# A change to a kernel

A Trainium2 kernel in raw Bass. Each change is traced through the code before it is run; then its result is given, and at the end why.

## The inputs

From the reference program:

~~~python
D_MODEL = 1024
BATCH = 1
SEQ = 512
DEPTH = 2
CHUNK = 64
N_MIXERS = 2
FOX_HEADS = 8
FOX_HEAD_DIM = D_MODEL // FOX_HEADS
Q_BLOCK = 128
RET_HEADS = 4
RET_QK_DIM = D_MODEL // RET_HEADS
RET_V_DIM = 2 * D_MODEL // RET_HEADS
D_FF = -(-8 * D_MODEL // (3 * 256)) * 256
ROPE_BASE = 10000.0
EPS = 1e-6
N_FOX_LAYERS = (DEPTH + 1) // 2
N_RET_LAYERS = DEPTH // 2
N_NSA_LAYERS = (DEPTH + N_MIXERS - 1) // N_MIXERS
N_DIFF_LAYERS = DEPTH // N_MIXERS
REL_BUCKETS = 32
REL_MAX_DIST = 128
N_BIAS_MAPS = 16
NSA_HEADS = 16
NSA_GROUPS = 4
NSA_HPG = NSA_HEADS // NSA_GROUPS
NSA_HEAD_DIM = D_MODEL // NSA_HEADS
NSA_WIDTH = NSA_HEADS * NSA_HEAD_DIM
NSA_KV = NSA_GROUPS * NSA_HEAD_DIM
CMP_BLOCK = 32
CMP_STRIDE = 16
CMP_HIDDEN = 2 * NSA_HEAD_DIM
SEL_BLOCK = 64
SEL_TOPK = 8
WINDOW = 512
NSA_QBLOCK = 64
NSA_SPLIT_SIZES = [NSA_WIDTH] + [NSA_KV] * 6 + [3 * NSA_HEADS, NSA_WIDTH]
NSA_IN = sum(NSA_SPLIT_SIZES)
DIFF_HEADS = 8
DIFF_HALF = D_MODEL // (2 * DIFF_HEADS)
def setup_inputs(seed=0):
    out = dict(first_inputs(seed))
    for name, value in second_inputs(seed + 1).items():
        if name != "x":
            out[name + "_2"] = value
    return out
def setup_inputs(seed=0):
    import zlib
    import numpy as np
    out = dict(_drawn_inputs(seed))
    spreads = {}
    factors = {}
    for name, (base, spread) in spreads.items():
        noise = np.random.default_rng([zlib.crc32(name.encode()), seed]).standard_normal(out[name].shape)
        drawn = base * np.exp(spread * noise) if base else spread * noise
        out[name] = __import__('jax').numpy.asarray(drawn.astype(out[name].dtype))
    for name, factor in factors.items():
        out[name] = (out[name] * factor).astype(out[name].dtype)
    return out
~~~

## The kernel

This version passes the check below. Parts that the changes do not touch are left out, as marked.

~~~python
import math
from contextlib import ExitStack
import numpy as np
import concourse.bass as bass
from concourse import mybir
F32 = mybir.dt.float32
F32R = mybir.dt.float32r
ACT = mybir.ActivationFunctionType
ALU = mybir.AluOpType
AX = mybir.AxisListType
S = 512
D = 1024
# ... lines 13 to 18 left out
RAW_SLOTS, HL_SLOTS = 4, 5
# ... lines 20 to 52 left out
FFG = [(0, 256)] + [(256 + g * 512, 512) for g in range(5)]
SEVENS = (1, 2, 3, 4)
STEPS = (("X", "A11"), ("Y", "S2"), ("W", "S1"), ("X", "A12"), ("Y", "S3"), ("W", "S4"), ("Z", "A22"))
# ... lines 56 to 58 left out
QUADS = ("B11", "B12", "B22", "B21")
# ... lines 60 to 62 left out
UNIT = ("B11", "T1", "T2", "B21", "T3", "B22", "T4")
UNIT_AFTER = {0: (("T1", 0),), 1: (("T1", 1),), 3: (("T2", 0), ("T2", 1)), 4: (("T3", 0),), 5: (("T3", 1),), 6: (("T4", 0),), 7: (("T4", 1),)}
UNIT_STEPS = (("X", "A11"), ("Z", "S1"), ("Y", "S2"), ("X", "A12"), ("Y", "S3"), ("W", "S4"), ("Z", "A22"))
UNIT_BANKS = {"X": (0, 1), "Z": (2, 3), "Y": (4, 5), "W": (6, 7)}
PAIRED_BANKS = (0, 1, 4, 5), (2, 3, 6, 7)
UNIT_PARTS = {"C11": (0, 0), "C12": (0, 1), "C21": (1, 0), "C22": (1, 1)}
def weight_chunks():
    loads, chunks, turn = [], [], [0]
    def slot():
        turn[0] += 1
        return (turn[0] - 1) % RAW_SLOTS
# ... lines 74 to 85 stand in the diff
            for c in range(2):
                chunks.append((2, 512, where[c], form, (n, c)))
    def seven(name, r0, rows, halves):
        first, n = len(loads), len(chunks)
        where = {q: first + k for k, q in enumerate(QUADS)}
# ... lines 91 to 93 left out
        for form in SEVEN:
# ... lines 95 to 99 left out
    def ffn(i):
        def gate_up(g):
            c0, n = FFG[g]
            block8(f"ffi{i}", (c0, n))
            block8(f"ffi{i}", (FF + c0, n))
        def down(g):
            c0, n = FFG[g]
# ... lines 107 to 119 left out
    for b in (0, 2, 1, 3, 5):
        block8("fox", (b * 512, 512))
# ... lines 122 to 131 stand in the diff
                plain("reto", r0, 2, ((half * 512, 512),))
    ffn(1)
# ... lines 134 to 144 left out
        block8("diff", (b * 512, 512))
    block8("diffo", (0, 512))
# ... lines 147 to 152 stand in the diff
DIFF_STEPS = 33
TAIL_PARTS = range(16 * len(DIFF_FILL) - 3, 16 * len(DIFF_FILL))
POST_BANKS = [6, 7, 4, 5]
CMP_BANK = 2
# ... lines 157 to 165 left out
        self.bank = {}
# ... lines 167 to 171 left out
    def up(self, name, *keys, step=1):
        v = self.count.get(name, 0) + step
        self.count[name] = v
        for key in keys:
            self.value[name, key] = v
        self.newest[name.split("_")[0]] = (name, v)
        return self.sem(name), step
    def at(self, name, key):
        if self.counting:
            return self.sem(name), 0
        return self.sem(name), self.value[name, key]
# ... lines 183 to 194 left out
        self.do, self.met = engine, {}
        self.use = self.split = self.held = self.flip = 0
        self.free = {b: [] for b in range(8)}
        self.formed = None
        self.unit = [None, None]
        self.x = [None] * 4
    def wait_ge(self, sem, value):
        if value and self.met.get(id(sem), 0) < value:
            self.met[id(sem)] = value
            self.do.wait_ge(sem, value)
# ... lines 205 to 207 left out
def stage_begins(lane, T, before):
    for engine in ("pe", "act", "dve", "pool"):
        lane.wait_ge(*T.end(engine, before))
class Memory:
    pass
def memory(nc, ctx, I, C, out, scratch, kept):
    M = Memory()
    M.I, M.C, M.scratch = I, C, scratch
    M.kept = kept.rearrange("(t p) n -> p t n", p=128)
    M.x_rows = I["x"][0].rearrange("(t p) n -> p t n", p=128)
    M.out_rows = out[0].rearrange("(t p) n -> p t n", p=128)
    M.W = {
        "fox": I["fox_w_in"][0], "foxo": I["fox_w_out"][0], "ret": I["ret_w_in"][0], "reto": I["ret_w_out"][0],
        "ffi0": I["ffn_w_in"][0], "ffi1": I["ffn_w_in"][1], "ffo0": I["ffn_w_out"][0], "ffo1": I["ffn_w_out"][1],
        "nsa": I["nsa_w_in_2"][0], "nsao": I["nsa_w_out_2"][0], "diff": I["diff_w_in_2"][0], "diffo": I["diff_w_out_2"][0],
    }
    n = [0]
    def sb(stack, name, shape, dt=F32):
        n[0] += 1
        return stack.enter_context(nc.sbuf_tensor(f"{name}_{n[0]}", shape, dt))
    M.bank = [ctx.enter_context(nc.psum_tensor(f"bank{i}", [128, 512], F32)) for i in range(8)]
# ... lines 229 to 233 left out
    M.X = sb(ctx, "x", [128, 4, D])
    M.HTh, M.HTl = sb(ctx, "hTh", [128, 8, S], F32R), sb(ctx, "hTl", [128, 8, S], F32R)
    M.ident = sb(ctx, "ident", [128, 128])
    M.xn = [sb(ctx, "xn", [128, D]) for _ in range(2)]
    M.raw = [sb(ctx, "raw", [128, 1024])[:, :] for _ in range(RAW_SLOTS)]
    M.hl = [(sb(ctx, "wh", [128, 1024], F32R), sb(ctx, "wl", [128, 1024], F32R)) for _ in range(HL_SLOTS)]
    M.smalls = sb(ctx, "smalls", [128, CELLS, 4])
    M.spare = [M.xn[k // 2][:, k % 2 * S:k % 2 * S + S] for k in range(4)]
    def norm_rows(stack, junk=512):
        return sb(stack, "gain", [128, D]), sb(stack, "junk", [128, junk]), sb(stack, "cells", [128, 4, 8])
    M.norm = {}
    with ExitStack() as stack:
        M.norm["n0"] = norm_rows(stack)
        M.factors, M.minus_half, M.nought = sb(stack, "factors", [1, D]), sb(stack, "minus", [1, 128]), sb(stack, "nought", [128, S])
    with ExitStack() as stack:
        f = M.fox = Memory()
        f.qT, f.kT, f.V = sb(stack, "qT", [128, 8, S]), sb(stack, "kT", [128, 8, S]), sb(stack, "V", [128, 4, D])
# ... lines 251 to 263 left out
        f.kept, f.form = [sb(stack, "kept", [128, 2, S]) for _ in range(2)], sb(stack, "form", [128, 1024])
        return f
    with ExitStack() as stack:
        M.ffn = [ffn()]
# ... lines 268 to 271 left out
    with ExitStack() as stack:
        r = M.ret = Memory()
        r.V = sb(stack, "Vr", [128, 4, 2048])
        with ExitStack() as sub:
            r.tmp = [sb(sub, "tmp", [128, 2, S]) for _ in range(2)]
        r.s = forms | {"S4": (sb(stack, "rsh", [128, 4, 256], F32R), sb(stack, "rsl", [128, 4, 256], F32R))}
        r.bst, r.mv, r.cell = sb(stack, "bst", [128, 16, 6]), sb(stack, "mv", [128, 16, 2]), sb(stack, "vcell", [128, 5, 16])
        with ExitStack() as sub:
            r.qk = [sb(sub, "qr", [128, 8, S]), sb(sub, "kr", [128, 8, S])]
            pT0 = sb(sub, "pTr", [128, 4, S])
# ... lines 282 to 293 stand in the diff
        M.form = M.ffn[1].form
        M.gained = [x[:, k:k + 2, :].rearrange("p k c -> p (k c)") for x in (M.ffn[1].sg, M.ffn[1].pr) for k in (0, 2)]
# ... lines 296 to 321 left out
            M.Y = [sb(stack, "Y", [128, 4, D])]
# ... lines 323 to 325 left out
        d.qT, d.kT, d.V, d.Z = (sb(stack, "qd", [128, 8, S]), sb(stack, "kd", [128, 8, S]), sb(stack, "vd", [128, 4, D]),
                                sb(stack, "zd", [128, 8, S]))
# ... lines 328 to 337 left out
        M.Y.append(sb(stack, "Y", [128, 4, D]))
# ... lines 339 to 345 left out
def form_buffer(M, where, name):
# ... lines 347 to 353 stand in the diff
    nk, width, where, form, _ = CHUNKS[n]
    if form is None:
        return M.raw[LOADS[where][5]][:, 0:nk * width]
    if is_unit(n):
        return unit_buffer(M, n, SUMS[form][0] if form in SUMS else form)
    return form_buffer(M, where, SUMS[form][0] if form in SUMS else form)[:, 0:nk * width]
def chunk_loaded(T, n):
    _, _, where, form, first = CHUNKS[n]
    if form in SUMS:
# ... lines 363 to 389 left out
def load_chunk(lane, T, M, n):
    name, r0, nk, cols, _, slot = LOADS[n]
# ... lines 392 to 394 left out
    for c0, k in cols:
        src = M.W[name][r0:r0 + nk * 128, c0:c0 + k].rearrange("(t p) n -> p t n", p=128)
        lane.do.dma_start(view[:, :, a:a + k], src).then_inc(*T.up(f"raw{slot}", n, step=16))
        a += k
def sp_program(sp, T, M):
    at, up = T.at, T.up
    def load_x(t):
# ... lines 402 to 409 stand in the diff
            sp.wait_ge(*at("dve_lo", last))
            if CHUNKS[last][3] is not None:
                sp.wait_ge(*at("dve_form", (CHUNKS[last][4], "T3")))
        load_chunk(sp, T, M, n)
    sp.do.dma_start(M.X[:, 0, 0:512], M.x_rows[:, 0, 0:512]).then_inc(*up("xleft", "x", step=16))
    sp.do.dma_start(M.X[:, 0, 512:1024], M.x_rows[:, 0, 512:1024]).then_inc(*up("x0", "x", step=16))
    sp.do.dma_start(M.factors[:, :], M.I["norm_mix"][0:1, :]).then_inc(*up("ldn0", "row", step=16))
# ... lines 417 to 440 left out
    for half in range(2):
# ... lines 442 to 461 left out
    at, up, I = T.at, T.up, M.I
# ... lines 463 to 496 left out
    at, up, f = T.at, T.up, M.fox
# ... lines 498 to 512 left out
    at, up, b = T.at, T.up, M.bias
# ... lines 514 to 522 left out
def pool_ret(pool, T, M):
    at, up, r = T.at, T.up, M.ret
# ... lines 525 to 531 left out
    for half in range(2):
        for w in range(2):
            for f in (0, 2):
                n, tb = half * 4 + f, r.tmp[c % 2]
                pool.wait_ge(*at("dve_rope", (w, n + 1, "sin")))
                pool.do.tensor_tensor(r.qk[w][:, n, :], r.qk[w][:, n, :], tb[:, 1, :], ALU.subtract).then_inc(*up("pool_rope", (w, n)))
                pool.wait_ge(*at("dve_rope", (w, n + 1, "cos")))
                pool.do.tensor_tensor(r.qk[w][:, n + 1, :], r.qk[w][:, n + 1, :], tb[:, 0, :], ALU.add).then_inc(
                    *up("pool_rope", (w, n + 1), ("pair", c)))
                c += 1
        if half == 0:
# ... lines 543 to 549 stand in the diff
def quarter(x, k, s):
    return x[:, 4 * k:4 * k + 4, 256 * s:256 * s + 256]
def pool_forms(pool, T, M):
    at, up = T.at, T.up
    def step(form, n, a, b, op):
        pool.do.tensor_tensor(M.ret.sum[form], a, b, op).then_inc(*up("pool_s", (form, n)))
        pool.wait_ge(*at("pool_s", (form, n)))
    def h(k, s):
        return quarter(M.HTh, k, s).bitcast(F32)
    def l(k, s):
        return quarter(M.HTl, k, s).bitcast(F32)
    for k in range(0, 8, 4):
        for name, key in turned("n2")(k, None):
            pool.wait_ge(*at(name, key))
    s1, s2, s3, s4 = (M.ret.sum[f] for f in ("S1", "S2", "S3", "S4"))
    step("S1", 0, h(0, 1), h(1, 1), ALU.add)
    step("S1", 1, s1, l(0, 1), ALU.add)
    step("S1", 2, s1, l(1, 1), ALU.add)
# ... lines 568 to 581 stand in the diff
    k, s = {"A11": (0, 0), "A12": (1, 0), "A22": (1, 1), "S3": (0, 1)}[form]
    return quarter(M.HTh, k, s), quarter(M.HTl, k, s)
def pool_nsa(pool, T, M):
    at, up, a, I = T.at, T.up, M.nsa, M.I
# ... lines 586 to 591 left out
    pool.do.dma_start(M.kept, M.X[:, :, :]).then_inc(*up("stx", "kept", step=16))
    def load_bt(h):
        src = bass.AP(tensor=M.scratch.tensor, offset=M.scratch.offset + h * 1024 + 384, ap=[[1, 128], [1, 512]])
# ... lines 595 to 598 left out
    def load_w1(n):
        src = I[f"nsa_cmp_w1_{n}_2"][0].rearrange("(t p) n -> p t n", p=128)
# ... lines 601 to 658 left out
def pool_diff(pool, T, M):
    at, up, d, I = T.at, T.up, M.diff, M.I
# ... lines 661 to 665 left out
    def load_bt(h):
        for m in range(2):
            k = 2 * h + m
            src = bass.AP(tensor=M.scratch.tensor, offset=M.scratch.offset + k * 1024 + 384, ap=[[1, 128], [1, 512]])
# ... lines 670 to 689 left out
    for part, cells in enumerate(OCELLS):
# ... lines 691 to 698 left out
    for name, key in pe.free[b]:
# ... lines 700 to 703 left out
def pe_product(pe, T, M, tag, mode, rows, operand, ready, width, freed, late=None, ahead_of_last=None, banks=None):
# ... lines 705 to 745 left out
    T.bank[tag] = [b]
# ... lines 747 to 750 left out
        for name, key in ready(k, None):
# ... lines 752 to 756 left out
    pe.free[b] = freed(0)
def pe_by_tile(pe, T, M, tags, operand, ready, freed, late=None, closes=None, mode="T", turn_at=3):
# ... lines 759 to 799 left out
    for j, (where, form) in enumerate(STEPS):
# ... lines 801 to 820 left out
def pe_unit(pe, T, M, u, turn):
    at = T.at
    for j, (where, form) in enumerate(UNIT_STEPS):
        n = pe.use
        pe.use += 2
        h, l = ret_form(M, form)
        if form[0] == "S":
            pe.wait_ge(*at("act_rs", form))
            pe.wait_ge(*at("dve_rs", form))
# ... lines 830 to 840 stand in the diff
                pe_bank(pe, T, b)
            elif where in ("X", "Z"):
                pe.wait_ge(*at("act_seed", (u, "Y" if where == "X" else "Z", r)))
            else:
                pe.wait_ge(*at("act_seed", (u, "Y" if j == 2 else "W", r)))
            for c in range(2):
                wh, wl, nk = chunk_views(M, n + c)
                pe_weights(pe, T, n + c)
                for k in range(nk):
                    x, y = h[:, c * nk + k, cols], l[:, c * nk + k, cols]
                    for q, (a, w) in enumerate([(x, wh), (x, wl), (y, wh)]):
                        end = c == 1 and k == nk - 1 and q == 2
                        i = pe.do.matmul(M.bank[b][:, :], a, w[:, k, :], start=j < 2 and c == 0 and k == 0 and q == 0, stop=end,
                                         skip_group_check=True)
                if r == 1 or c == 1:
                    i.then_inc(*T.up("pe_product", *[("ret unit", u, j, r)] * c, *[("chunk", n + c)] * r))
def seven_form(f, g, form):
    a, b = f.ah[g % 2], f.al[g % 2]
    if form in f.s:
# ... lines 860 to 874 left out
    for half in range(2):
# ... lines 876 to 906 left out
    for half in range(2):
# ... lines 908 to 914 left out
        pe.free[bi] = [("act_ht", (norm, t, half)), ("dve_ht", (norm, t, half))]
def dve_frees(name, tag):
    return lambda o: [(name, (tag, o))]
def pe_busy(pe, T, M, times):
    pe.wait_ge(*T.at("dve_half", "nought"))
    for _ in range(times):
# ... lines 921 to 927 left out
        pe.free[b] = [("act_gain", c)]
# ... lines 929 to 941 left out
    at, up, f, h_ = T.at, T.up, M.fox, halves(M)
    ready = turned("n0")
# ... lines 944 to 963 left out
        pe.free[b] = [("dve_max", ("fox", n))]
# ... lines 965 to 971 left out
        pe.free[b] = [("act_pt", ("fox", n))]
# ... lines 973 to 1006 left out
def pe_ffn(pe, T, M, i, late, closes):
    at, up, f, ready, h_ = T.at, T.up, M.ffn[i], turned(late[0]), halves(M)
# ... lines 1009 to 1046 left out
def pe_ret(pe, T, M):
    at, up, r, h_ = T.at, T.up, M.ret, halves(M)
    ready = turned("n2")
    pe.flip ^= 1
    pe_by_tile(pe, T, M, ["ret v0"], h_, ready, lambda tag, o: [("act_out", (tag, o))], late=("n2", {2: (3,)}),
               turn_at=2)
    for half in range(2):
# ... lines 1054 to 1061 stand in the diff
            pe_bank(pe, T, j)
            for w in range(2):
# ... lines 1064 to 1068 left out
            i.then_inc(*up("pe_score", ("ret", h, j)))
            pe.free[j] = [("dve_decay", (h, j))]
    scores(0)
    for h in range(4):
        if h < 3:
            scores(h + 1)
# ... lines 1075 to 1081 stand in the diff
                                 start=j == 0, stop=j == i)
            t.then_inc(*up("pe_pv", ("ret", h, i)))
            pe.free[b] = [("act_y", (h, i))]
    T.note("pe", "ret attention")
    def turn(g):
        banks = T.bank["ret turn", g] = PAIRED_BANKS[g == 2]
        for t in range(4):
            b = banks[t]
            pe_bank(pe, T, b)
            pe.wait_ge(*at("dve_gated", (g, t)))
# ... lines 1092 to 1094 left out
            i.then_inc(*up("pe_turned", ("ret", g, t)))
            pe.free[b] = [("act_ht", ("ret", g, t)), ("dve_ht", ("ret", g, t))]
    def out_group(g):
# ... lines 1098 to 1103 left out
        if g == 3:
            pe_by_tile(pe, T, M, tags, operand, y_ready, lambda tag, o: [("dve_x", (tag, o))], closes=("n3", {1: (0,), 2: (1,), 3: (2,)}))
# ... lines 1106 to 1112 stand in the diff
    out_group(0)
    turn(1)
# ... lines 1115 to 1120 left out
def pe_nsa(pe, T, M):
    at, up, a, h_ = T.at, T.up, M.nsa, halves(M)
    ready = turned("n4")
# ... lines 1124 to 1132 left out
    pe.free[b] = [("dve_pe", 1)]
# ... lines 1134 to 1146 left out
        pe.free[b] = [("act_hid", w)]
# ... lines 1148 to 1157 left out
    pe.free[b] = [("dve_gate", "copy")]
# ... lines 1159 to 1164 left out
    pe.free[b] = [("act_kcmp", "hi"), ("dve_kcmp", "lo")]
# ... lines 1166 to 1171 left out
    pe.free[b] = [("dve_vcmp", "values")]
    pe.flip = 1
# ... lines 1174 to 1185 left out
        pe.free[CMP_BANK] = [("dve_cmp", (2 * t + par, 3, "max")) for par in range(2)]
# ... lines 1187 to 1196 left out
        qs, pe.free[b] = slice(i * 128, i * 128 + 128), [("dve_max", ("nsa", n))]
# ... lines 1198 to 1213 left out
        pe.free[b] = [("dve_pt" if nsa_dve(n) else "act_pt", ("nsa", n))]
# ... lines 1215 to 1267 left out
    at, up, d, h_ = T.at, T.up, M.diff, halves(M)
    ready = turned("n5")
# ... lines 1270 to 1276 left out
    pe.free[b] = [("dve_sub", "subln")]
# ... lines 1278 to 1286 left out
        T.bank[tag] = [6, 7, 6, 7]
# ... lines 1288 to 1325 left out
        pe.free[b] = [("act_pt", ("diff", n))]
# ... lines 1327 to 1348 left out
        pe.free[b] = [("dve_pr", k)]
# ... lines 1350 to 1397 left out
    pe.flip = 0
# ... lines 1399 to 1402 left out
def act_split(act, T, M):
    n = act.split
    if n == len(CHUNKS):
        return
    act.split += 1
    src = chunk_source(M, n)
    act.wait_ge(*chunk_loaded(T, n))
    if n >= HL_SLOTS:
        act.wait_ge(*T.at("pe_product", ("chunk", n - HL_SLOTS)))
    nk, width = CHUNKS[n][0:2]
    if width in BESIDE:
        act.wait_ge(*T.at("pool_blank", "beside"))
        act.do.activation(chunk_views(M, n)[0], src.rearrange("p (t n) -> p t n", t=nk), ACT.Copy).then_inc(*T.up("act_hi", n))
        return
    act.do.activation(M.hl[n % HL_SLOTS][0][:, 0:src.shape[1]], src, ACT.Copy).then_inc(*T.up("act_hi", n))
# ... lines 1418 to 1421 left out
def act_product(act, T, M, chunks, n_out=0, take=None):
    for c in range(chunks):
        if c == chunks - 1:
            for o in range(n_out):
                take(o)
        act_split(act, T, M)
def act_by_tile(act, T, M, take=None, late=None):
# ... lines 1429 to 1441 left out
    _, junk, cells = M.norm[norm]
# ... lines 1443 to 1450 left out
    for half in range(2):
# ... lines 1452 to 1456 left out
        for half in range(2):
# ... lines 1458 to 1495 left out
    at, up, f = T.at, T.up, M.fox
    act_by_tile(act, T, M, late=("n0", {1: (2,), 2: (3,)}))
# ... lines 1498 to 1502 left out
        act.do.activation(u, u, ACT.Exp, scale=-1.0).then_inc(*up("act_f", "exp"))
        act.wait_ge(*at("act_f", "exp"))
        act.do.activation(u, u, ACT.Ln, bias=1.0).then_inc(*up("act_f", "ln"))
# ... lines 1506 to 1523 left out
        act.do.activation(buf, buf, ACT.Exp, bias=mx, scale=-1.0, accum_out=sm).then_inc(*up("act_exp", ("fox", n)))
# ... lines 1525 to 1556 left out
    at, up, f = T.at, T.up, M.ffn[i]
# ... lines 1558 to 1574 left out
    def high(g, form):
        act.wait_ge(*at("dve_sum", (i, g, form)))
        act.do.activation(seven_form(f, g, form)[0], seven_sum(f, form), ACT.Copy).then_inc(*up("act_s", (i, g, form)))
# ... lines 1578 to 1608 left out
        for _ in range(3):
# ... lines 1610 to 1656 left out
        for half in range(2):
# ... lines 1658 to 1673 left out
def act_ret(act, T, M):
    at, up, r = T.at, T.up, M.ret
    def take_v(h):
        def take(o):
            if h == 0:
                stage_begins(act, T, "ffn0")
            act.wait_ge(*at("pe_product", (f"ret v{h}", o)))
            act.do.activation(r.V[:, o, h * 512:h * 512 + 512], M.bank[T.bank[f"ret v{h}"][o]][:, :], ACT.Copy).then_inc(
                *up("act_out", (f"ret v{h}", o)))
        return take
# ... lines 1684 to 1690 stand in the diff
            act.wait_ge(*at("stx", "ret"))
        act.do.activation(ret_form(M, form)[0], M.ret.sum[form], ACT.Copy).then_inc(*up("act_rs", form))
    act_by_tile(act, T, M, take_v(0), late=("n2", {2: (3,)}))
    act_product(act, T, M, 4)
    act_product(act, T, M, 4)
    act_product(act, T, M, 4, 4, take_v(1))
    act_split(act, T, M)
    high("S1")
    act_split(act, T, M)
# ... lines 1700 to 1711 stand in the diff
        for i in (3, 2, 1, 0):
# ... lines 1713 to 1716 left out
            act.wait_ge(*at("pe_pv", ("ret", h, i)))
# ... lines 1718 to 1754 stand in the diff
            act.wait_ge(*at("pe_turned", ("ret", g, t)))
# ... lines 1756 to 1767 stand in the diff
                    seed(u, "Y", "X", 0, i)
                if j == 1:
                    keep(u, i)
                if j == 2:
                    seed(u, "W", "Y", 2, i)
                if j == 3:
                    silu(u, "C11", i)
                if j == 4:
# ... lines 1776 to 1786 stand in the diff
            act_product(act, T, M, 2)
# ... lines 1788 to 1798 left out
def act_nsa(act, T, M):
    at, up, a = T.at, T.up, M.nsa
    bank = T.bank
    act_by_tile(act, T, M)
    def take_c(o):
        stage_begins(act, T, "ffn1")
        act.wait_ge(*at("pe_product", ("nsa c", o)))
        for g2 in range(2):
            g, src = 2 * (o % 2) + g2, M.bank[bank["nsa c"][o]][64 * g2:64 * g2 + 64, :]
# ... lines 1808 to 1827 left out
    def hidden(w):
        act.wait_ge(*at("pe_cmp", ("hidden", w)))
        act.wait_ge(*at("dve_pev", w))
        src = M.bank[bank["nsa hidden", w]][:, 0:128].rearrange("p (g c) -> p g c", g=4)[:, :, 0:31]
# ... lines 1832 to 1913 left out
def act_diff(act, T, M):
# ... lines 1915 to 1963 left out
    def silu(k):
        for o in (k, k + 1):
            act.wait_ge(*at("act_z", (f"diff z{o // 4 * 4}", o % 4)))
        act.do.activation(d.Z[:, k:k + 2, :], d.Z[:, k:k + 2, :], ACT.Silu).then_inc(*up("act_silu", ("diff z", k), ("diff z", k + 1)))
    def high(k):
        act.wait_ge(*at("dve_pr", k))
        act.do.activation(M.HTh[:, k, :], d.pr[k], ACT.Copy).then_inc(*up("act_ht", ("diff o", k)))
# ... lines 1971 to 2009 left out
def dve_split(dve, T, M):
    n = dve.split
    if n == len(CHUNKS):
        return
    dve.split += 1
    src = chunk_source(M, n)
    m = src.shape[1]
    wh, wl = M.hl[n % HL_SLOTS]
    dve.wait_ge(*T.at("act_hi", n))
    nk, width = CHUNKS[n][0:2]
    if width in BESIDE:
        h, l, _ = chunk_views(M, n)
        dve.do.tensor_tensor(l, src.rearrange("p (t n) -> p t n", t=nk), h.bitcast(F32), ALU.subtract).then_inc(*T.up("dve_lo", n))
        return
    dve.do.tensor_tensor(wl[:, 0:m], src, wh[:, 0:m].bitcast(F32), ALU.subtract).then_inc(*T.up("dve_lo", n))
    if is_unit(n):
        base = CHUNKS[n][4][0]
        for form, c in UNIT_AFTER.get(n - base, ()):
            dve_unit_sum(dve, T, M, base + c, n, form)
        return
    for form in AFTER.get(CHUNKS[n][3], ()):
        dve_sum(dve, T, M, n, form)
def dve_unit_sum(dve, T, M, n, done, form):
    where, key = CHUNKS[n][2], CHUNKS[n][4]
    x, y = {"T1": ("B12", "B11"), "T2": ("B22", "T1"), "T3": ("B22", "B12"), "T4": ("B21", "T2")}[form]
    for q in (x, y):
        if q in where:
            dve.wait_ge(*T.at(f"raw{LOADS[where[q]][5]}", where[q]))
    dve.wait_ge(*T.at("dve_lo", done))
# ... lines 2039 to 2045 stand in the diff
        dve.unit[key[1]] = key[0] + 2 * UNIT.index("T2") + key[1]
    buffer = {"T1": "B11", "T2": "form"}
    out, a, b = (unit_buffer(M, n, buffer.get(q, q)) for q in ({"T1": "B11", "T2": "form", "T3": "B12", "T4": "B21"}[form], x, y))
    dve.do.tensor_tensor(out, a, b, ALU.subtract).then_inc(*T.up("dve_form", (key, form)))
def dve_sum(dve, T, M, n, form):
    nk, width, where, own, first = CHUNKS[n]
    x, y = SUMS[form][1:3]
    for q in (x, y):
        if q in where:
            dve.wait_ge(*T.at(f"raw{LOADS[where[q]][5]}", where[q]))
    dve.wait_ge(*T.at("dve_lo", n))
# ... lines 2057 to 2069 left out
def dve_product(dve, T, M, chunks, n_out=0, take=None):
    for c in range(chunks):
        if c == chunks - 1:
            for o in range(n_out):
                take(o)
        dve_split(dve, T, M)
# ... lines 2076 to 2134 left out
def dve_add_and_scale(dve, T, M, norm, tag, half):
    add = dve_add(dve, T, M, tag, half)
# ... lines 2137 to 2180 left out
    def take_v(half):
        def take(o):
            stage_begins(dve, T, "n0")
            dve.wait_ge(*at("pe_product", (f"fox v{half}", o)))
            dve.do.tensor_copy(f.V[:, o, half * 512:half * 512 + 512], M.bank[T.bank[f"fox v{half}"][o]][:, :]).then_inc(
                *up("dve_out", (f"fox v{half}", o)))
        return take
# ... lines 2188 to 2320 left out
    def low(g, form):
        h, l = seven_form(f, g, form)
        dve.wait_ge(*at("act_s", (i, g, form)))
        dve.do.tensor_tensor(l, seven_sum(f, form), h.bitcast(F32), ALU.subtract).then_inc(*up("dve_s", (i, g, form)))
# ... lines 2325 to 2501 left out
def dve_ret(dve, T, M):
    at, up, r = T.at, T.up, M.ret
    cos, sin = r.cs[:, 0, :], r.cs[:, 1, :]
    def take_rope(half, w):
        def take(o):
            n, tag = half * 4 + o, f"ret qk{half}{w}"
            c = 4 * half + 2 * w + o // 2
            ps, tb = M.bank[T.bank[tag][o]][:, :], r.tmp[c % 2]
            stage_begins(dve, T, "ffn0")
            dve.wait_ge(*at("pe_product", (tag, o)))
            dve.wait_ge(*at("ldcs", "turns"))
            if o % 2 == 0:
                dve.do.tensor_tensor(r.qk[w][:, n, :], ps, cos, ALU.mult).then_inc(*up("dve_rope", (w, n, "cos")))
                if c >= 2:
                    dve.wait_ge(*at("pool_rope", ("pair", c - 2)))
                dve.do.tensor_tensor(tb[:, 0, :], ps, sin, ALU.mult).then_inc(*up("dve_rope", (w, n, "sin")))
            else:
                dve.do.tensor_tensor(tb[:, 1, :], ps, sin, ALU.mult).then_inc(*up("dve_rope", (w, n, "sin")))
                dve.do.tensor_tensor(r.qk[w][:, n, :], ps, cos, ALU.mult).then_inc(*up("dve_rope", (w, n, "cos")))
        return take
    dve_by_tile(dve, T, M, late=("n2", {2: (3,)}))
    def low(form):
        h, l = ret_form(M, form)
        dve.wait_ge(*at("act_rs", form))
        dve.do.tensor_tensor(l, M.ret.sum[form], h.bitcast(F32), ALU.subtract).then_inc(*up("dve_rs", form))
    for w in range(2):
        dve_product(dve, T, M, 4, 4, take_rope(0, w))
    dve_product(dve, T, M, 4)
    dve_split(dve, T, M)
    low("S1")
# ... lines 2532 to 2546 stand in the diff
            if h >= 2:
                dve.wait_ge(*at("pe_pv", ("ret", h - 2, 0)))
            elif h == 1:
                for t in (2, 3):
                    dve.wait_ge(*at("pe_turned", ("n2", t, 1)))
            n = 512 - 128 * j
            dve.do.tensor_tensor(r.pT[h % 2][j][:, j * 128:], M.bank[j][:, 0:n], r.DT[:, h, 0:n], ALU.mult).then_inc(*up("dve_decay", (h, j)))
    def normalise(h, i):
# ... lines 2555 to 2562 left out
        dve.do.tensor_scalar(v, var, 1.0, EPS, ALU.mult, ALU.add).then_inc(*up("dve_ycell", (h, i, "v")))
# ... lines 2564 to 2569 left out
        dve.wait_ge(*at("dve_ycell", (key, "half")))
        dve.do.scalar_tensor_tensor(out=o, in0=a, scalar=1.5, in1=y, op0=ALU.add, op1=ALU.mult).then_inc(*up("dve_ycell", (key, "o")))
# ... lines 2572 to 2578 stand in the diff
        if h == 2:
            dve_split(dve, T, M)
# ... lines 2581 to 2600 stand in the diff
        ks = slice(g % 2 * 4, g % 2 * 4 + 4)
        for t in range(4):
            ts = slice(t * 128, t * 128 + 128)
            pv = M.bank[T.bank["ret turn", g][t]][:, :].rearrange("p (k c) -> p k c", k=4)
# ... lines 2605 to 2620 stand in the diff
                if j == 5:
                    join(u, "C12", i)
# ... lines 2623 to 2634 stand in the diff
        if g < 2:
# ... lines 2636 to 2642 left out
def dve_nsa(dve, T, M):
    at, up, a, bank = T.at, T.up, M.nsa, T.bank
    def take_v(o):
        stage_begins(dve, T, "ffn1")
        dve.wait_ge(*at("pe_product", ("nsa v", o)))
        dve.do.tensor_copy(a.V[:, o, :], M.bank[bank["nsa v"][o]][:, :]).then_inc(*up("dve_out", ("nsa v", o)))
    def take_c(o):
        dve.wait_ge(*at("act_kvc", o))
        for g2 in range(2):
            g, src = 2 * (o % 2) + g2, M.bank[bank["nsa c"][o]][64 * g2:64 * g2 + 64, :]
# ... lines 2653 to 2680 left out
    for w in range(2):
        src = by_step(M.bank[bank["nsa positions"]][0:64, w * 32:w * 32 + 32])
# ... lines 2683 to 2720 left out
    def largest(n):
# ... lines 2722 to 2729 left out
        c0 = 32 if beside(n) else 0
# ... lines 2731 to 2797 left out
    def take_v(tag, o):
        half = int(tag[-1])
        stage_begins(dve, T, "nsa")
        dve.wait_ge(*at("pe_product", (tag, o)))
        dve.do.tensor_copy(d.V[:, o, half * 512:half * 512 + 512], M.bank[bank[tag][o]][:, :]).then_inc(*up("dve_out", (tag, o)))
# ... lines 2803 to 2857 left out
    def join(n):
        L = 128 * (n % 4 + 1)
        b0, b1, r1 = d.rows[n % 6][:, 0:L], d.seconds[n % 3][:, 0:L], M.smalls[:, (2 * n + 1) % CELLS, 2:3]
        dve.wait_ge(*at("pool_weigh", ("diff", n, 1)))
        if n % 4 == 3:
            dve.wait_ge(*at("dve_weigh", ("diff", n)))
        dve.do.scalar_tensor_tensor(out=b0, in0=b1, scalar=r1, in1=b0, op0=ALU.mult, op1=ALU.add).then_inc(*up("dve_join", n))
# ... lines 2865 to 2889 left out
    def gated(k):
        dve.wait_ge(*at("pe_turned", ("diff o", k)))
        dve.wait_ge(*at("dve_sub", "subln"))
        dve.wait_ge(*at("act_silu", ("diff z", k)))
        dve.do.scalar_tensor_tensor(out=d.pr[k], in0=M.bank[k % 4][:, :], scalar=d.subl[:, k:k + 1], in1=d.Z[:, k, :], op0=ALU.mult,
                                    op1=ALU.mult).then_inc(*up("dve_pr", k))
    def low(k):
        dve.wait_ge(*at("act_ht", ("diff o", k)))
        dve.do.tensor_tensor(M.HTl[:, k, :], d.pr[k], M.HTh[:, k, :].bitcast(F32), ALU.subtract).then_inc(*up("dve_ht", ("diff o", k)))
# ... lines 2899 to 2956 left out
def kernel(**inputs):
# ... lines 2958 to 2961 left out
    for name in NAMES:
        a = np.ascontiguousarray(inputs[name])
        arrays[f"in_{name}"] = a
        I[name] = nc.dram_tensor(f"in_{name}", a.shape, mybir.dt.from_np(a.dtype), kind="ExternalInput").ap()
# ... lines 2966 to 2969 left out
    scratch = nc.dram_tensor("bias_by_lag", [16, 1024], F32, kind="Internal").ap()
# ... lines 2971 to 2974 left out
~~~

## The check

Each version is built for the chip and then run in the instruction-level simulator with its race detector on. The run must end, and the outputs must be finite and agree with the reference within bounds. A version can fail by a data race, a semaphore race, a deadlock, NaN or inf, wrong values, a read of memory that it has not written, or a refusal by the build. The simulator fills memory that was never written with NaN and refuses most reads of bytes that still belong to an earlier tile.

## Change 1, to the kernel above

~~~diff
--- before.py
+++ after.py
@@ -74,12 +74,12 @@
     def plain(name, r0, nk, cols):
         chunks.append((nk, sum(n for _, n in cols), len(loads), None, None))
         loads.append((name, r0, nk, cols, len(chunks) - 1, slot()))
-    def unit(name, c0):
+    def unit(name, c0, more):
         n, where = len(chunks), ({}, {})
         for q in QUADS:
             for c in range(2):
                 where[c][q] = len(loads)
-                at = slot() if q[1] == "1" else RAW_SLOTS + (c if q == "B22" else 2 + c)
+                at = slot() if q[1] == "1" else more + (c if q == "B22" else 2 + c)
                 loads.append((name, 512 * (int(q[1]) - 1) + 256 * c, 2, ((c0 + 512 * (int(q[2]) - 1), 512),),
                               n + 2 * UNIT.index(HELD[q]) + c, at))
         for form in UNIT:
@@ -122,10 +122,10 @@
     block8("foxo", (0, 512))
     block8("foxo", (512, 512))
     ffn(0)
-    for b in (4, 0, 2, 5, 1, 3, 6, 7):
+    for b in (4, 0, 2, 5, 1, 3):
         block8("ret", (b * 512, 512))
-    for b in (8, 10):
-        unit("ret", b * 512)
+    for b in (6, 8, 10):
+        unit("ret", b * 512, RAW_SLOTS if b > 6 else RAW_SLOTS + 4)
     for g in range(4):
         for half in range(2):
             for r0 in range(g * 512, g * 512 + 512, 256):
@@ -147,6 +147,7 @@
     block8("diffo", (512, 512))
     return loads, chunks
 LOADS, CHUNKS = weight_chunks()
+UNITS = sorted({chunk[4][0] for chunk in CHUNKS if isinstance(chunk[4], tuple)})
 BEFORE = [max((m for m in range(n) if LOADS[m][5] == load[5]), default=None) for n, load in enumerate(LOADS)]
 LOWER_READ = ("chunk", next(n for name, r0, _, cols, n, _ in LOADS if (name, r0, cols[0][0]) == ("nsa", 256, 3120)))
 DIFF_FILL = [("diff q4", "F"), ("diff k4", "F"), ("diff v1", "T"), ("diff z0", "F"), ("diff z4", "F")]
@@ -282,12 +283,15 @@
             r.pT = [[pT0[:, j, :] for j in range(4)], M.spare]
             r.sum = {form: x.rearrange("p (k s) -> p k s", k=4) for form, x in (
                 ("S1", pT0[:, 0:2, :].rearrange("p j c -> p (j c)")), ("S2", pT0[:, 2:4, :].rearrange("p j c -> p (j c)")),
-                ("S3", M.xn[1][:, :]), ("S4", pT0[:, 0:2, :].rearrange("p j c -> p (j c)")))}
+                ("S3", pT0[:, 0:2, :].rearrange("p j c -> p (j c)")), ("S4", pT0[:, 2:4, :].rearrange("p j c -> p (j c)")))}
             r.DT, r.cs = sb(sub, "DT", [128, 4, S]), sb(sub, "cs", [128, 2, S])
         M.raw += [sb(stack, "more", [128, 1024])[:, :] for _ in range(4)]
-        r.form = [sb(stack, "rform", [128, 1024]) for _ in range(2)]
+        M.raw += [r.V[:, 2, 1024:2048], r.V[:, 3, 1024:2048], M.xn[0][:, :], M.xn[1][:, :]]
+        gate_forms = [sb(stack, "rform", [128, 1024])[:, :] for _ in range(2)]
+        r.form = [[r.V[:, c, 1024:2048] for c in range(2)], gate_forms, gate_forms]
         r.gs1 = {"C12": M.spare[0:2], "C22": M.spare[2:4]}
-        r.gs, r.p5 = sb(stack, "gs", [128, 8, S]), sb(stack, "p5", [128, 2, S])
+        r.gs, gate_p5 = sb(stack, "gs", [128, 8, S]), sb(stack, "p5", [128, 2, S])
+        r.p5 = [pT0[:, 0:2, :], gate_p5[:, :, :], gate_p5[:, :, :]]
         M.norm["n3"] = norm_rows(stack)
     with ExitStack() as stack:
         M.ffn.append(ffn())
@@ -347,7 +351,7 @@
     return M.form[:, :] if name == "form" else M.raw[LOADS[where[name]][5]]
 def unit_buffer(M, n, name):
     where, c = CHUNKS[n][2], CHUNKS[n][4][1]
-    return M.ret.form[c][:, :] if name == "form" else M.raw[LOADS[where[name]][5]]
+    return M.ret.form[UNITS.index(CHUNKS[n][4][0])][c] if name == "form" else M.raw[LOADS[where[name]][5]]
 def is_unit(n):
     return isinstance(CHUNKS[n][4], tuple)
 def chunk_source(M, n):
@@ -402,8 +406,13 @@
         sp.do.dma_start(M.X[:, t, :], M.x_rows[:, t, :]).then_inc(*up(f"x{t}", "x", step=16))
     def load_weights(n):
         slot = LOADS[n][5]
-        if BEFORE[n] is None and slot >= RAW_SLOTS:
+        if BEFORE[n] is None and RAW_SLOTS <= slot < RAW_SLOTS + 4:
             sp.wait_ge(*at("pe_score", ("ret", 3, 3)))
+        if BEFORE[n] is None and slot >= RAW_SLOTS + 4:
+            stage_begins(sp, T, "ffn0")
+            for t in (2, 3):
+                for half in range(2):
+                    sp.wait_ge(*at("pe_turned", ("n2", t, half)))
         if BEFORE[n] is not None:
             last = LOADS[BEFORE[n]][4]
             sp.wait_ge(*at("act_hi", last))
@@ -543,7 +552,7 @@
             pool_forms(pool, T, M)
     T.note("pool", "ret attention")
     T.note("pool", "ret gates")
-    pool.wait_ge(*at("pe_product", ("ret unit", 1, 2, 1)))
+    pool.wait_ge(*at("pe_product", ("ret unit", 2, 2, 1)))
     for t in range(4):
         pool.do.dma_start(M.X[:, t, :], M.kept[:, t, :]).then_inc(*up(f"ldx{t}", ("back", "ret"), step=16))
     T.note("pool", "ret")
@@ -568,14 +577,12 @@
     step("S2", 0, s1, h(0, 0), ALU.subtract)
     step("S2", 2, s2, l(0, 0), ALU.subtract)
     pool.wait_ge(*at("dve_rs", "S1"))
-    step("S4", 0, h(1, 0), s2, ALU.subtract)
-    step("S4", 2, s4, l(1, 0), ALU.add)
-    for t in (2, 3):
-        for half in range(2):
-            pool.wait_ge(*at("pe_turned", ("n2", t, half)))
     step("S3", 0, h(0, 0), h(0, 1), ALU.subtract)
     step("S3", 1, s3, l(0, 0), ALU.add)
     step("S3", 2, s3, l(0, 1), ALU.subtract)
+    pool.wait_ge(*at("dve_rs", "S2"))
+    step("S4", 0, h(1, 0), s2, ALU.subtract)
+    step("S4", 2, s4, l(1, 0), ALU.add)
 def ret_form(M, form):
     if form in M.ret.s:
         return [x[:, :, :] for x in M.ret.s[form]]
@@ -830,11 +837,11 @@
         for r in range(2):
             if j == 6 and r == 1:
                 for i in range(2):
-                    pe.free[UNIT_BANKS["X"][i]] = [("act_silu", ("ret g", u, "C11", i))]
+                    pe.free[UNIT_BANKS["X"][i]] = [("act_unit", (u, "C11", i))]
                     pe.free[UNIT_BANKS["Y"][i]] = [("act_seed", (u, "Z", i)), ("dve_unit", (u, "C22", i))]
                     pe.free[UNIT_BANKS["W"][i]] = [("dve_unit", (u, "C12", i))]
-                    pe.free[UNIT_BANKS["Z"][i]] = [("act_silu", ("ret g", u, "C21", i))]
-                if u == 1:
+                    pe.free[UNIT_BANKS["Z"][i]] = [("act_unit", (u, "C21", i))]
+                if u == 2:
                     turn()
             b, cols = UNIT_BANKS[where][r], slice(r * 128, r * 128 + 128)
             if j < 2:
@@ -1054,8 +1061,11 @@
         for w in range(2):
             pe_product(pe, T, M, f"ret qk{half}{w}", "F", 8, h_, ready, 512,
                        lambda o: [("dve_rope", (w, half * 4 + o, "sin")), ("dve_rope", (w, half * 4 + o, "cos"))])
-        pe_product(pe, T, M, f"ret v{1 + half}", "T", 8, h_, ready, 512, dve_frees("act_out", f"ret v{1 + half}"))
-    pe_product(pe, T, M, "ret v3", "T", 8, h_, ready, 512, dve_frees("act_out", "ret v3"))
+        if half == 0:
+            pe_product(pe, T, M, "ret v1", "T", 8, h_, ready, 512, dve_frees("act_out", "ret v1"))
+            pe.flip ^= 1
+    assert T.bank["ret qk11"] == [4, 5, 6, 7]
+    pe_unit(pe, T, M, 0, None)
     def scores(h):
         for j in range(4):
             n = 512 - 128 * j
@@ -1075,7 +1085,10 @@
         for i in (3, 2, 1, 0):
             b = 4 + i
             pe_bank(pe, T, b)
-            pe.wait_ge(*at("act_out", (f"ret v{h}", 3)))
+            if h < 2:
+                pe.wait_ge(*at("act_out", (f"ret v{h}", 3)))
+            else:
+                pe.wait_ge(*(at("act_unit", (0, "C21", 1)) if h == 2 else at("dve_unit", (0, "C12", 1))))
             for j in range(i + 1):
                 pe.wait_ge(*at("dve_decay", (h, j)))
                 t = pe.do.matmul(M.bank[b][:, :], r.pT[h % 2][j][:, i * 128:i * 128 + 128], r.V[:, j, h * 512:h * 512 + 512],
@@ -1106,7 +1119,7 @@
             return
         for half, tag in enumerate(tags):
             pe_product(pe, T, M, tag, "T", 4, operand, y_ready, 512, dve_frees("dve_x", tag), banks=PAIRED_BANKS[half ^ (g == 2)])
-    for u in range(2):
+    for u in (1, 2):
         pe_unit(pe, T, M, u, lambda: turn(0))
     pe.flip = 0
     T.note("pe", "ret gates")
@@ -1684,7 +1697,7 @@
     def high(form):
         act.wait_ge(*at("pool_s", (form, 2)))
         if form == "S3":
-            act.wait_ge(*at("pe_product", ("ret v3", 3)))
+            act.wait_ge(*at("pe_product", ("ret qk11", 3)))
         elif form == "S4":
             act.wait_ge(*at("pool_rope", ("pair", 7)))
         else:
@@ -1700,12 +1713,58 @@
     high("S2")
     act_product(act, T, M, 2)
     act_product(act, T, M, 4)
-    act_product(act, T, M, 4, 4, take_v(2))
-    high("S4")
-    act_product(act, T, M, 2)
-    for o in range(4):
-        take_v(3)(o)
+    def gs(u, q, i):
+        return r.gs1[q][i] if u == 1 and q in r.gs1 else r.gs[:, 4 * UNIT_PARTS[q][0] + 2 * UNIT_PARTS[q][1] + i, :]
+    def bank(where, i):
+        return M.bank[UNIT_BANKS[where][i]][:, :]
+    def seed(u, to, of, j, i):
+        act.wait_ge(*at("pe_product", ("ret unit", u, j, i)))
+        if to == "Z":
+            act.wait_ge(*at("act_seed", (u, "p5", i)))
+        elif u == 0:
+            for part in ("sin", "cos"):
+                act.wait_ge(*at("dve_rope", (1, UNIT_BANKS[to][i], part)))
+        elif u == 1:
+            act.wait_ge(*at("act_y", (3, UNIT_BANKS[to][i] - 4)))
+        else:
+            act.wait_ge(*at("dve_unit", (u - 1, "C22" if to == "Y" else "C12", i)))
+        if to == "Y" and u == 2:
+            act.wait_ge(*at("act_seed", (u - 1, "Z", i)))
+        act.do.activation(bank(to, i), bank(of, i), ACT.Copy).then_inc(*up("act_seed", (u, to, i)))
+    def keep(u, i):
+        act.wait_ge(*at("pe_product", ("ret unit", u, 1, i)))
+        if u == 0:
+            act.wait_ge(*at("dve_rs", "S3"))
+        if u == 2:
+            act.wait_ge(*at("dve_unit", (u - 1, "C12", i)))
+            act.wait_ge(*at("dve_unit", (u - 1, "C22", i)))
+        act.do.activation(r.p5[u][:, i, :], bank("Z", i), ACT.Copy).then_inc(*up("act_seed", (u, "p5", i)))
+    def values(q, i):
+        t = 2 * UNIT_PARTS[q][0] + i
+        act.wait_ge(*at("pe_product", ("ret unit", 0, 3 if q == "C11" else 6, i)))
+        for c in range(2):
+            act.wait_ge(*(at("dve_form", (CHUNKS[UNITS[0] + c][4], "T4")) if q == "C11" else
+                          at("dve_lo", UNITS[0] + 2 * UNIT.index("B22") + c)))
+        act.do.activation(r.V[:, t, 1024:1536], bank("X" if q == "C11" else "Z", i), ACT.Copy).then_inc(*up("act_unit", (0, q, i)))
     high("S3")
+    for j in range(7):
+        for i in range(2):
+            if j == 0:
+                seed(0, "Y", "X", 0, i)
+            if j == 1:
+                keep(0, i)
+            if j == 2:
+                seed(0, "W", "Y", 2, i)
+            if j == 3:
+                values("C11", i)
+            if j == 4:
+                seed(0, "Z", "Y", 4, i)
+            if j < 6:
+                act_split(act, T, M)
+        if j == 2:
+            high("S4")
+    for i in range(2):
+        values("C21", i)
     for h in range(4):
         if h == 2:
             act_split(act, T, M)
@@ -1718,37 +1777,16 @@
             act.do.activation(r.V[:, i, h * 512:h * 512 + 512], M.bank[4 + i][:, :], ACT.Identity, bias=r.cell[:, 4, m:m + 1],
                               scale=r.cell[:, 3, m:m + 1]).then_inc(*up("act_y", (h, i)))
     T.note("act", "ret attention")
-    def gs(u, q, i):
-        return r.gs1[q][i] if u == 0 and q in r.gs1 else r.gs[:, 4 * UNIT_PARTS[q][0] + 2 * UNIT_PARTS[q][1] + i, :]
-    def bank(where, i):
-        return M.bank[UNIT_BANKS[where][i]][:, :]
-    def seed(u, to, of, j, i):
-        act.wait_ge(*at("pe_product", ("ret unit", u, j, i)))
-        if to == "Z":
-            act.wait_ge(*at("act_seed", (u, "p5", i)))
-        elif u == 0:
-            act.wait_ge(*at("act_y", (3, UNIT_BANKS[to][i] - 4)))
-        else:
-            act.wait_ge(*at("dve_unit", (u - 1, "C22" if to == "Y" else "C12", i)))
-        if to == "Y" and u:
-            act.wait_ge(*at("act_seed", (u - 1, "Z", i)))
-        act.do.activation(bank(to, i), bank(of, i), ACT.Copy).then_inc(*up("act_seed", (u, to, i)))
-    def keep(u, i):
-        act.wait_ge(*at("pe_product", ("ret unit", u, 1, i)))
-        if u:
-            act.wait_ge(*at("dve_unit", (u - 1, "C12", i)))
-            act.wait_ge(*at("dve_unit", (u - 1, "C22", i)))
-        act.do.activation(r.p5[:, i, :], bank("Z", i), ACT.Copy).then_inc(*up("act_seed", (u, "p5", i)))
     def silu(u, q, i):
         if q in ("C11", "C21"):
             act.wait_ge(*at("pe_product", ("ret unit", u, 3 if q == "C11" else 6, i)))
-            if u:
-                act.wait_ge(*at("dve_gated", (2 * (u - 1) + UNIT_PARTS[q][1], 2 * UNIT_PARTS[q][0] + i)))
+            if u == 2:
+                act.wait_ge(*at("dve_gated", (UNIT_PARTS[q][1], 2 * UNIT_PARTS[q][0] + i)))
             src = bank("X" if q == "C11" else "Z", i)
         else:
             act.wait_ge(*at("dve_unit", (u, q, i)))
             src = gs(u, q, i)
-        act.do.activation(gs(u, q, i), src, ACT.Silu).then_inc(*up("act_silu", ("ret g", u, q, i)))
+        act.do.activation(gs(u, q, i), src, ACT.Silu).then_inc(*up("act_unit", (u, q, i)))
     def turn(g):
         ks = slice(g % 2 * 4, g % 2 * 4 + 4)
         for t in range(4):
@@ -1756,12 +1794,12 @@
             act.do.activation(M.HTh[:, ks, t * 128:t * 128 + 128], M.bank[T.bank["ret turn", g][t]][:, :].rearrange("p (k c) -> p k c", k=4),
                               ACT.Copy).then_inc(*up("act_ht", ("ret", g, t)))
     act_split(act, T, M)
-    for u in range(2):
+    for u in (1, 2):
         for j in range(7):
             if j == 6:
                 for i in range(2):
                     silu(u, "C12", i)
-                if u:
+                if u == 2:
                     turn(0)
             for i in range(2):
                 if j == 0:
@@ -1776,11 +1814,11 @@
                     seed(u, "Z", "Y", 4, i)
                 if j == 5:
                     silu(u, "C22", i)
-                if j == 6 and u == 0:
+                if j == 6 and u == 1:
                     silu(u, "C21", i)
                 act_split(act, T, M)
     for i in range(2):
-        silu(1, "C21", i)
+        silu(2, "C21", i)
     T.note("act", "ret gates")
     for g in range(3):
         for _ in range(2):
@@ -2039,7 +2077,10 @@
     if form != "T1":
         dve.wait_ge(*T.at("dve_form", (key, {"T2": "T1", "T3": "T2", "T4": "T2"}[form])))
     if form == "T2":
-        dve.wait_ge(*T.at("pe_score", ("ret", 3, 3)))
+        if key[0] > UNITS[0] + 1:
+            dve.wait_ge(*T.at("pe_score", ("ret", 3, 3)))
+        else:
+            stage_begins(dve, T, "ffn0")
         if dve.unit[key[1]] is not None:
             dve.wait_ge(*T.at("dve_lo", dve.unit[key[1]]))
             dve.wait_ge(*T.at("dve_form", (CHUNKS[dve.unit[key[1]]][4], "T4")))
@@ -2532,15 +2573,41 @@
     dve_split(dve, T, M)
     low("S2")
     dve_product(dve, T, M, 2, 4, take_rope(1, 0))
-    dve_product(dve, T, M, 4, 4, take_rope(1, 1))
     dve_product(dve, T, M, 4)
-    low("S4")
-    dve_product(dve, T, M, 2)
+    for o in range(4):
+        take_rope(1, 1)(o)
+    def gs(u, q, i):
+        if u == 0:
+            return r.V[:, 2 * UNIT_PARTS[q][0] + i, 1536:2048]
+        return r.gs1[q][i] if u == 1 and q in r.gs1 else r.gs[:, 4 * UNIT_PARTS[q][0] + 2 * UNIT_PARTS[q][1] + i, :]
+    def join(u, q, i):
+        dve.wait_ge(*at("act_seed", (u, "Z", i)) if q == "C22" else at("pe_product", ("ret unit", u, 5, i)))
+        dve.wait_ge(*at("act_seed", (u, "p5", i)))
+        if u == 0:
+            for c in range(2):
+                dve.wait_ge(*at("dve_form", (CHUNKS[UNITS[0] + c][4], "T4")))
+        if u == 1:
+            dve.wait_ge(*at("pe_pv", ("ret", 3, 0)))
+        dve.do.tensor_tensor(gs(u, q, i), r.p5[u][:, i, :], M.bank[UNIT_BANKS["Y" if q == "C22" else "W"][i]][:, :], ALU.add).then_inc(
+            *up("dve_unit", (u, q, i)))
+    for j in range(7):
+        if j < 6:
+            dve_split(dve, T, M)
+        if j == 0:
+            low("S3")
+        if j < 6:
+            dve_split(dve, T, M)
+        if j == 2:
+            low("S4")
+        for i in range(2):
+            if j == 4:
+                join(0, "C22", i)
+            if j == 5:
+                join(0, "C12", i)
     def decay(h):
         if h == 0:
             dve.wait_ge(*at("dve_rs", "S4"))
-        elif h == 1:
-            dve.wait_ge(*at("dve_rs", "S3"))
+            dve.wait_ge(*at("dve_unit", (0, "C12", 1)))
         for j in range(4):
             dve.wait_ge(*at("pe_score", ("ret", h, j)))
             dve.wait_ge(*at("lddt", "decay"))
@@ -2572,7 +2639,6 @@
         dve.wait_ge(*at("dve_ycell", (key, "o")))
         dve.do.scalar_tensor_tensor(out=nm, in0=mean, scalar=-1.0, in1=o, op0=ALU.mult, op1=ALU.mult).then_inc(*up("dve_ycell", (h, i, "shift")))
     decay(0)
-    low("S3")
     for h in range(4):
         if h < 3:
             decay(h + 1)
@@ -2581,20 +2647,11 @@
         for i in (3, 2, 1, 0):
             normalise(h, i)
     T.note("dve", "ret attention")
-    def gs(u, q, i):
-        return r.gs1[q][i] if u == 0 and q in r.gs1 else r.gs[:, 4 * UNIT_PARTS[q][0] + 2 * UNIT_PARTS[q][1] + i, :]
-    def join(u, q, i):
-        dve.wait_ge(*at("act_seed", (u, "Z", i)) if q == "C22" else at("pe_product", ("ret unit", u, 5, i)))
-        dve.wait_ge(*at("act_seed", (u, "p5", i)))
-        if u == 0:
-            dve.wait_ge(*at("pe_pv", ("ret", 3, 0)))
-        dve.do.tensor_tensor(gs(u, q, i), r.p5[:, i, :], M.bank[UNIT_BANKS["Y" if q == "C22" else "W"][i]][:, :], ALU.add).then_inc(
-            *up("dve_unit", (u, q, i)))
     def gated(u, q):
         for i in range(2):
-            h, o = 2 * u + UNIT_PARTS[q][1], 2 * UNIT_PARTS[q][0] + i
+            h, o = 2 * (u - 1) + UNIT_PARTS[q][1], 2 * UNIT_PARTS[q][0] + i
             ys = r.V[:, o, h * 512:h * 512 + 512]
-            dve.wait_ge(*at("act_silu", ("ret g", u, q, i)))
+            dve.wait_ge(*at("act_unit", (u, q, i)))
             dve.wait_ge(*at("act_y", (h, o)))
             dve.do.tensor_tensor(ys, ys, gs(u, q, i), ALU.mult).then_inc(*up("dve_gated", (h, o)))
     def turn(g):
@@ -2605,16 +2662,16 @@
             dve.wait_ge(*at("act_ht", ("ret", g, t)))
             dve.do.tensor_tensor(M.HTl[:, ks, ts], pv, M.HTh[:, ks, ts].bitcast(F32), ALU.subtract).then_inc(*up("dve_ht", ("ret", g, t)))
     dve_split(dve, T, M)
-    for u in range(2):
+    for u in (1, 2):
         for j in range(7):
-            if j == 6 and u:
+            if j == 6 and u == 2:
                 turn(0)
             dve_split(dve, T, M)
             dve_split(dve, T, M)
-            if j == 2 and u:
-                gated(0, "C21")
-            if j == 4 and u == 0:
-                gated(0, "C11")
+            if j == 2 and u == 2:
+                gated(1, "C21")
+            if j == 4 and u == 1:
+                gated(1, "C11")
             for i in range(2):
                 if j == 4:
                     join(u, "C22", i)
@@ -2623,12 +2680,12 @@
     T.note("dve", "ret gates")
     dve.x = [("back", "ret")] * 4
     for q in ("C22", "C12"):
-        gated(0, q)
+        gated(1, q)
     for g in range(3):
         for half in range(2):
             if g == 0:
                 for q in (("C11", "C21"), ("C22", "C12"))[half]:
-                    gated(1, q)
+                    gated(2, q)
             dve_product(dve, T, M, 2, 4, dve_add(dve, T, M, f"ret out{g} {half}", half))
         if g == 0:
             turn(1)
~~~

### Trace

1. Inventory of the diff.
- `unit` takes `more`, the base for the B22 and B21 slots. The ret blocks 6 and 7 (v2, v3) become a third unit at `b = 6` with base 8.
- `UNITS` is added. The S3 sum moves to pT0[0:2] and the S4 sum to pT0[2:4].
- `M.raw` slots 8..11 are r.V[:,2,1024:2048], r.V[:,3,1024:2048], xn[0] and xn[1]. `r.form[0]` is r.V[:,c,1024:2048]. `r.p5[0]` is pT0[0:2].
- SP first-use waits change, and the pool X reload waits on unit 2.
- Pool form order: S3, then S4.
- PE runs unit 0 after qk11, and the PV waits change.
- ACT gains a unit 0 loop with `values`. `act_silu` becomes `act_unit` in the ret gates.
- DVE gains a unit 0 loop with `join`. The decay waits change, and gates are renumbered to u = 1, 2.

2. Banks. The assert puts qk11 in 4..7. The added `pe.flip ^= 1` makes qk10 reuse v1's banks 0..3, freed by `act_out`. Unit 0 opens X (0,1) and Z (2,3) through `pe_bank`, which waits for qk10's ropes. ACT seeds Y and W after `dve_rope (1, UNIT_BANKS[to][i], part)`. For Y that is n = 4,5 and for W n = 6,7, exactly the qk11 tiles in those banks. The qk11 matmuls set the written bits over the whole banks, so later matmuls without start add to the seed. The Trainium skill (PSUM) says ACT writes leave those bits alone.

3. Chunk positions. Six blocks of 4 give 24 chunks. After the by-tile part, ACT does 4+4+4+1+1+2+4 = 20 and DVE 8+4+1+1+2+4 = 20. In later units `seed` at j = 0 waits for a product of chunks 0 and 1 before any split in the loop, so the lead L is at least 2. Unit 0's loop then splits 12, and 12+2 = 14 covers the unit. The two splits around attention bring unit 1 to the same lead. Does attention stall? Unit 1's B11 and B12 loads precede the B22 load that waits on `pe_score (3,3)`, so the h == 2 split has its data.

4. Sums. S3 overwrites the S1 sum after `dve_rs S1`. S4 is built in place over S2 after `dve_rs S2`, which itself follows `act_rs S2`. Both DVE lows precede rope (1,0), so the pool, which runs forms before its second rope half, is not in a cycle. `high("S3")` overwrites HTh quarter (0,1) after `ret qk11, 3`, the last product needing the plain quarter. `high("S4")` waits for pair 7. All DVE ropes are issued before the unit loop, so this is met.

5. p5[0] shares bytes with the S3 sum. `keep(0, i)` waits `dve_rs S3`. DVE does that low at j == 0, ACT reaches keep at j == 1, and nothing depends backwards. `decay(0)` writes pT0 after `dve_rs S4` and `dve_unit (0,"C12",1)`, which ends all p5 reads and both later splits. These are DVE waits on DVE's own reads.

6. xn as slots 10 and 11 holds B21 and then T4. SP waits for ffn0's end and `pe_turned n2` at t = 2,3. The last readers are chunks 12 and 13, split by j == 5 at the latest on DVE before `join C12`. `decay(0)` waits on that join before `decay(1)` writes the spare. The removed `dve_rs S3` wait at h == 1 is no longer needed, because S3 left xn.

7. V as form buffers, rows 0 and 1. T2(c) lies in V[:,c,1024:2048]. Its readers are the T2 split (chunks 4,5) and T4, issued after chunks 6 and 7. `values("C11")` writes cols 1024:1536 of rows 0,1 after both T4 increments. `join C12` writes cols 1536:2048 of the same rows and also waits T4. By ACT j == 3, at least 8 chunks are split, so T4 can arrive. These rows are ordered.

8. V as raw slots, rows 2 and 3. B22(c) lies in V[:,2+c,1024:2048]. `UNIT.index("B22")` is 5, so its split chunks are 10 and 11. `values("C21")` waits `dve_lo` of UNITS[0]+10+c, ordering its half.
Who orders the other half? `join(0,"C22",i)` writes r.V[:, 2+i, 1536:2048].

9. DVE trip by trip with L = 2: j = 0 splits chunks 2,3; j = 1 splits 4,5; j = 2 splits 6,7; j = 3 splits 8,9; j = 4 splits 10,11, then `join(0,"C22",0)` and `join(0,"C22",1)`. `dve_lo` for 10 reads V[:,2,1024:2048], and 11 reads V[:,3,1024:2048].
Join waits for `act_seed (0,"Z",i)`, `act_seed (0,"p5",i)` and `dve_form T4` for both c. The Z seed follows product j = 4, which uses chunks 8,9. T4 follows chunks 6,7. None implies completion of `dve_lo` 10 or 11.
ACT's read is covered, since `dve_lo` waits `act_hi`. DVE's own read is not covered by these waits of `join`.

10. Does being on one engine close it? The Trainium skill (VectorE) says the DRAIN is a start-to-start gap and not a data-visibility fence, and measures only read-after-write as stale. It does not state how a same-engine write-after-read is judged. The kernel itself orders such pairs: `decay(0)` waits `dve_rs S4`, T1 over B11 waits `dve_lo done`, T2 waits the previous unit's `dve_lo` and T4, and `stage_begins` waits on the lane's own engine. Join even waits T4 on DVE, which protects rows 0,1 and gives nothing for the reads by chunks 10 and 11 in rows 2,3. The suspicion stays open.

11. Remaining places. PV for h = 2 waits `act_unit (0,"C21",1)`, issued after C11. For h = 3 it waits `dve_unit (0,"C12",1)`, issued after C22. Token rows 2·part+i match the V tiles. Unit 1's `join` waits `pe_pv (3,0)` for spare. Seeds at u = 1 wait `act_y (3, ·)`. The reload waits unit 2, j = 2, after the last use of S1 and S2. `act_unit` is raised by ACT only and `dve_unit` by DVE only. Slots 8..11 are loaded once.

12. Weighing. Values, banks and progress come out consistent. The one pair that `join`'s own waits leave open is `dve_lo` of chunks 10 and 11 against `join(0,"C22",i)` in V rows 2,3. Without another wait between the two it would be a missing order on every schedule, though values would probably be right. If the detector demands order within DVE, as the kernel's own waits suggest, and nothing else orders the pair, a data race is reported first. If it accepts FIFO order there, the version likely passes.

Verdict before the run: it fails with a data race (chance of passing: 39 in 100).

### Result

The version passed the check. It also gave the right result on a Trainium2 chip.

## Why change 1 passed

A near version deadlocked:

~~~text
DeadlockException: Deadlock detected!
simulate(): machine quiescent with 10 timeline(s) still parked — deadlock:
  Core 0: ACT waits for DVE, DVE waits for ACT.
  Core 0: ACT is stuck at I-12287 (Activation, kernel.py:1748): s_dve_lo (Sem109) is 146 and must be >= 147. DVE I-15650 (TensorTensor, kernel.py:2062) would add 1, but DVE is stuck at it; 201 more instructions would add to it.
  Core 0: DVE is stuck at I-15650 (TensorTensor, kernel.py:2062): s_act_hi (Sem108) is 146 and must be >= 147. ACT I-12290 (Activation, kernel.py:1430) would add 1, but comes 2 instructions after I-12287, where ACT is stuck; 201 more instructions would add to it.
[cut]
~~~

From that version to this one:

~~~diff
--- before.py
+++ after.py
@@ -1744,6 +1744,6 @@
         act.wait_ge(*at("pe_product", ("ret unit", 0, 3 if q == "C11" else 6, i)))
         for c in range(2):
-            act.wait_ge(*at("dve_form", (CHUNKS[UNITS[0] + c][4], "T4")))
-            act.wait_ge(*at("dve_lo", UNITS[0] + 2 * UNIT.index("B22") + c))
+            act.wait_ge(*(at("dve_form", (CHUNKS[UNITS[0] + c][4], "T4")) if q == "C11" else
+                          at("dve_lo", UNITS[0] + 2 * UNIT.index("B22") + c)))
         act.do.activation(r.V[:, t, 1024:1536], bank("X" if q == "C11" else "Z", i), ACT.Copy).then_inc(*up("act_unit", (0, q, i)))
     high("S3")
~~~

The tightest place is `values`, which writes `r.V[:, t, 1024:1536]` over bytes lent to unit 0. For "C11" (t = 0, 1) the bytes are `r.form[0]`, whose last reader is form T4. For "C21" (t = 2, 3) they are the raw slots holding B22, whose last readers are chunks 10 and 11 of the unit. The conditional wait takes `dve_form` T4 in the first case and `dve_lo` in the second.

The near version took both waits for both quarters. At ACT j == 3 it therefore needed the low part of B22, while `act_split` for that chunk comes after `values("C11", i)`. `dve_split` itself waits for `act_hi`.

The message shows this cycle. ACT's Activation needs `s_dve_lo` >= 147 and has 146. DVE's TensorTensor needs `s_act_hi` >= 147 and has 146. The ACT instruction that would add it comes 2 later in the stuck queue.

In the passing version T4 follows chunks 6 and 7, already split on ACT by then. "C21" is taken after the loop, when 10 and 11 are split. The deciding rule comes from code and message: an engine must not wait for a product of its own later instruction.

The trace in hindsight. The forecast was wrong. Steps 9 and 12 turned `join(0,"C22",i)` after `dve_lo` of chunks 10 and 11 into a race. It is true that none of `join`'s own waits orders that pair. Both are DVE instructions, and the later one writes what the earlier one reads; but at j == 4, before `join`, DVE also splits chunk 14, and the T1 sum that follows waits for that chunk's `dve_lo`, which covers 10 and 11. The Trainium skill (PSUM) gives VectorE a strict FIFO queue. Its VectorE page describes the pipe flush between ops but adds that a next op that is not held starts earlier, so the flush alone proves no order. The stale cases it measures are reads after writes. Step 10 stated this, yet step 12 let protective waits elsewhere stand as evidence of a checker rule.

Step 9's walk with L = 2 used only a lower bound. All four C11 waits are the same for i = 0 and 1, so the near version stuck at i = 0. With one `dve_lo` per chunk, its counts give a lead of 5, so chunks 10 and 11 are split earlier than the walk shows.

Steps 7 and 8 did read both waits in `values` correctly and found that T4 could arrive.

To carry over. When a buffer is lent to a phase that splits work between ACT and DVE, check for each early write that its own wait, or a wait or an explicit drain ahead of it on its engine, covers the last reader of exactly those bytes and that no awaited increment depends on a later instruction of the waiting engine. A later DVE write over bytes an earlier DVE instruction only reads is weak ground for forecasting a race before every DVE wait issued between the two has been traced.
